# A change to a kernel

A Trainium2 kernel in Tile for eight cores. Each change is traced through the code before it is run; then its result is given, and at the end why.

## The reference

~~~python
import jax
import jax.numpy as jnp
from jax import lax
import numpy as np
D_MODEL = 1024
BATCH = 1
SEQ = 2048
DEPTH = 1
CHUNK = 64
N_META = 16
HEAD_DIM = 64
N_Q_HEADS = 16
N_KV_HEADS = 2
Q_PER_KV = N_Q_HEADS // N_KV_HEADS
ATTN_WIDTH = N_Q_HEADS * HEAD_DIM
KV_WIDTH = N_KV_HEADS * HEAD_DIM
WINDOW = 128
WINDOW_CHUNKS = WINDOW // CHUNK
ROT_DIM = HEAD_DIM // 4
ROPE_THETA = 500000.0
POOL_WINDOWS = (2, 4, 8, 16)
N_POOL_GROUPS = len(POOL_WINDOWS)
POOL_WIDTH = D_MODEL
POOL_GROUP_DIM = POOL_WIDTH // N_POOL_GROUPS
MIX_WIDTH = ATTN_WIDTH + POOL_WIDTH
SPLIT_SIZES = (ATTN_WIDTH, KV_WIDTH, KV_WIDTH, ATTN_WIDTH, POOL_WIDTH, POOL_WIDTH)
IN_WIDTH = sum(SPLIT_SIZES)
SPLIT_POINTS = tuple(int(s) for s in np.cumsum(SPLIT_SIZES)[:-1])
EPS = 1e-6
NEG_INF = -1e30
kernel_name = "hymba_swa_sink_pool_hybrid"
def rms_norm(x, gain):
    xf = x.astype(jnp.float32)
    y = xf * lax.rsqrt(jnp.mean(xf * xf, axis=-1, keepdims=True) + EPS)
    return (y * gain.astype(jnp.float32)).astype(x.dtype)
def partial_rotary(x, pos):
    half = ROT_DIM // 2
    inv_freq = ROPE_THETA ** (-jnp.arange(half, dtype=jnp.float32) * (2.0 / ROT_DIM))
    ang = pos.astype(jnp.float32)[:, None] * inv_freq[None, :]
    cos = jnp.cos(ang)[None, :, None, :]
    sin = jnp.sin(ang)[None, :, None, :]
    xr = x[..., :ROT_DIM].astype(jnp.float32)
    x1, x2 = xr[..., :half], xr[..., half:]
    rot = jnp.concatenate([x1 * cos - x2 * sin, x2 * cos + x1 * sin], axis=-1)
    return jnp.concatenate([rot.astype(x.dtype), x[..., ROT_DIM:]], axis=-1)
def sink_attention(q, k, v, valid, sinks):
    s = jnp.einsum("bnqhgd,bnkhd->bnhgqk", q, k, preferred_element_type=jnp.float32)
    s = s.astype(jnp.float32) * (HEAD_DIM ** -0.5)
    s = jnp.where(valid[None, :, None, None, None, :], s, NEG_INF)
    sink = sinks.astype(jnp.float32).reshape(N_KV_HEADS, Q_PER_KV)[None, None, :, :, None, None]
    m = jnp.maximum(jnp.max(s, axis=-1, keepdims=True), sink)
    p = jnp.exp(s - m)
    denom = jnp.sum(p, axis=-1, keepdims=True) + jnp.exp(sink - m)
    p = (p / denom).astype(v.dtype)
    return jnp.einsum("bnhgqk,bnkhd->bnqhgd", p, v)
def chunked_window_attention(q, k, v, sinks):
    b, L = q.shape[0], q.shape[1]
    n_chunks = (L - N_META) // CHUNK
    q = q.reshape(b, L, N_KV_HEADS, Q_PER_KV, HEAD_DIM)
    q_meta, q_real = q[:, :N_META], q[:, N_META:]
    k_meta, k_real = k[:, :N_META], k[:, N_META:]
    v_meta, v_real = v[:, :N_META], v[:, N_META:]
    o_meta = sink_attention(q_meta[:, None], k_meta[:, None], v_meta[:, None],
                            jnp.ones((1, N_META), dtype=bool), sinks)[:, 0]
    q_c = q_real.reshape(b, n_chunks, CHUNK, N_KV_HEADS, Q_PER_KV, HEAD_DIM)
    k_c = k_real.reshape(b, n_chunks, CHUNK, N_KV_HEADS, HEAD_DIM)
    v_c = v_real.reshape(b, n_chunks, CHUNK, N_KV_HEADS, HEAD_DIM)
    chunk_idx = jnp.arange(n_chunks)
    meta_shape = (b, n_chunks, N_META, N_KV_HEADS, HEAD_DIM)
    k_parts = [jnp.broadcast_to(k_meta[:, None], meta_shape)]
    v_parts = [jnp.broadcast_to(v_meta[:, None], meta_shape)]
    valid_parts = [jnp.ones((n_chunks, N_META), dtype=bool)]
    for shift in range(WINDOW_CHUNKS - 1, -1, -1):
        pad = ((0, 0), (shift, 0), (0, 0), (0, 0), (0, 0))
        k_parts.append(jnp.pad(k_c, pad)[:, :n_chunks])
        v_parts.append(jnp.pad(v_c, pad)[:, :n_chunks])
        valid_parts.append(jnp.broadcast_to((chunk_idx >= shift)[:, None], (n_chunks, CHUNK)))
    k_win = jnp.concatenate(k_parts, axis=2)
    v_win = jnp.concatenate(v_parts, axis=2)
    valid = jnp.concatenate(valid_parts, axis=1)
    o_real = sink_attention(q_c, k_win, v_win, valid, sinks)
    o_real = o_real.reshape(b, n_chunks * CHUNK, N_KV_HEADS, Q_PER_KV, HEAD_DIM)
    o = jnp.concatenate([o_meta, o_real], axis=1)
    return o.reshape(b, L, ATTN_WIDTH)
def multiscale_pool_mixer(u, w_pool, pool_scale):
    b, L = u.shape[0], u.shape[1]
    uf = u.astype(jnp.float32).reshape(b, L, N_POOL_GROUPS, POOL_GROUP_DIM)
    cs = jnp.pad(jnp.cumsum(uf, axis=1), ((0, 0), (1, 0), (0, 0), (0, 0)))
    t = jnp.arange(L)
    means = []
    for g, w in enumerate(POOL_WINDOWS):
        lo = jnp.maximum(t + 1 - w, 0)
        csg = cs[:, :, g]
        win_sum = csg[:, 1:] - csg[:, lo]
        count = (t + 1 - lo).astype(jnp.float32)[None, :, None]
        means.append(win_sum / count)
    pooled = jnp.stack(means, axis=2) - uf
    mixed = jnp.einsum("blgc,gcd->blgd", pooled, w_pool.astype(jnp.float32))
    return (mixed.reshape(b, L, POOL_WIDTH) * pool_scale.astype(jnp.float32)).astype(u.dtype)
def setup_float32(seed: int = 0) -> dict:
    key = jax.random.key(0)
    ks = jax.random.split(key, 9)
    f32 = jnp.float32
    x = jax.random.normal(ks[0], (BATCH, SEQ, D_MODEL), f32)
    meta_tokens = jax.random.normal(ks[1], (N_META, D_MODEL), f32)
    norm_gain = 1.0 + 0.02 * jax.random.normal(ks[2], (DEPTH, D_MODEL), f32)
    w_in = jax.random.normal(ks[3], (DEPTH, D_MODEL, IN_WIDTH), f32) * (D_MODEL ** -0.5)
    attn_sinks = jax.random.normal(ks[4], (DEPTH, N_Q_HEADS), f32)
    w_pool = jax.random.normal(ks[5], (DEPTH, N_POOL_GROUPS, POOL_GROUP_DIM, POOL_GROUP_DIM), f32) * (POOL_GROUP_DIM ** -0.5)
    pool_scale = 1.0 + 0.1 * jax.random.normal(ks[6], (DEPTH, POOL_WIDTH), f32)
    w_out = jax.random.normal(ks[7], (DEPTH, MIX_WIDTH, D_MODEL), f32) * (MIX_WIDTH ** -0.5)
    final_norm_gain = 1.0 + 0.02 * jax.random.normal(ks[8], (D_MODEL,), f32)
    return {"x": x, "meta_tokens": meta_tokens, "norm_gain": norm_gain, "w_in": w_in,
            "attn_sinks": attn_sinks, "w_pool": w_pool, "pool_scale": pool_scale,
            "w_out": w_out, "final_norm_gain": final_norm_gain}
def reference_float32(x, meta_tokens, norm_gain, w_in, attn_sinks, w_pool, pool_scale, w_out, final_norm_gain):
    b = x.shape[0]
    meta = jnp.broadcast_to(meta_tokens[None].astype(x.dtype), (b, N_META, D_MODEL))
    h = jnp.concatenate([meta, x], axis=1)
    L = h.shape[1]
    pos = jnp.arange(L, dtype=jnp.int32)
    for layer in range(DEPTH):
        z = rms_norm(h, norm_gain[layer])
        proj = jnp.einsum("bld,de->ble", z, w_in[layer])
        q, k, v, g_attn, u_pool, g_pool = jnp.split(proj, SPLIT_POINTS, axis=-1)
        q = partial_rotary(q.reshape(b, L, N_Q_HEADS, HEAD_DIM), pos)
        k = partial_rotary(k.reshape(b, L, N_KV_HEADS, HEAD_DIM), pos)
        v = v.reshape(b, L, N_KV_HEADS, HEAD_DIM)
        o_attn = chunked_window_attention(q, k, v, attn_sinks[layer])
        o_pool = multiscale_pool_mixer(u_pool, w_pool[layer], pool_scale[layer])
        gated = jnp.concatenate([jax.nn.silu(g_attn) * o_attn, jax.nn.silu(g_pool) * o_pool], axis=-1)
        h = h + jnp.einsum("ble,ed->bld", gated, w_out[layer])
    return rms_norm(h, final_norm_gain)[:, N_META:]
_drawn_inputs = setup_float32
def setup_float32(seed=0):
    import zlib
    import numpy as np
    out = dict(_drawn_inputs(seed))
    spreads = {}
    factors = {'meta_tokens': 2.77, 'norm_gain': 5.472, 'attn_sinks': 8.0, 'final_norm_gain': 2.996}
    for name, (base, spread) in spreads.items():
        noise = np.random.default_rng([zlib.crc32(name.encode()), seed]).standard_normal(out[name].shape)
        drawn = base * np.exp(spread * noise) if base else spread * noise
        out[name] = jnp.asarray(drawn.astype(out[name].dtype))
    for name, factor in factors.items():
        out[name] = (out[name] * factor).astype(out[name].dtype)
    return out
def setup_inputs():
    return {k: jnp.asarray(v).astype(jnp.bfloat16) for k, v in setup_float32(0).items()}
def reference(**inputs):
    out = reference_float32(**{k: v.astype(jnp.float32) for k, v in inputs.items()})
    return jax.tree.map(lambda v: v.astype(jnp.bfloat16), out)
~~~

## The kernel

This version passes the check below.

~~~python
import numpy as np
import ml_dtypes
from concourse import mybir, bass
from concourse.libnrt import PhysicalAddress
import concourse.libnrt as libnrt
BF = mybir.dt.bfloat16
F32 = mybir.dt.float32
ALU = mybir.AluOpType
ACTF = mybir.ActivationFunctionType
AX = mybir.AxisListType
E = mybir.EngineType
EPS = 1e-6
NC_ = 352
KH, KQ, KM = 0, 64, 320
ZH, ZQ, ZM, ZN = 0, 64, 320, 384
NS = 128
def input_shard_spec():
    return {}
def core_table():
    half = 8
    inv = 500000.0 ** (-np.arange(half, dtype=np.float64) * (2.0 / 16))
    tab = np.zeros((8, 128, 2 * NC_), np.float32)
    stab = np.zeros((8, 128, NS + 2), np.float32)
    for r in range(8):
        pos = np.zeros(NC_)
        pos[KQ:KM] = 16 + 256 * r + np.arange(256)
        pos[KH:KQ] = (16 + 256 * r - 64 + np.arange(64)) if r else np.arange(64) % 16
        pos[KM:KM + 16] = np.arange(16)
        ang = pos[None, :] * inv[:, None]
        C = np.ones((128, NC_))
        S = np.zeros((128, NC_))
        for kv in range(2):
            b = kv * 64
            C[b:b + 8] = np.cos(ang)
            C[b + 8:b + 16] = np.cos(ang)
            S[b:b + 8] = -np.sin(ang)
            S[b + 8:b + 16] = np.sin(ang)
        tab[r, :, 0:NC_] = C
        tab[r, :, NC_:2 * NC_] = S
        sel = np.zeros((128, NS))
        for j in range(64):
            sel[j if r else 64 + j % 16, j] = 1.0
        for j in range(16):
            for w in range(2):
                sel[64 + j, 64 + 32 * w + j] = 1.0
        stab[r, :, 0:NS] = sel
        stab[r, :, NS + 1] = 1.0
        if r == 0:
            stab[r, 0:64, NS] = -1e30
            stab[r, 0:64, NS + 1] = -3.0
    return tab.astype(ml_dtypes.bfloat16), stab.astype(ml_dtypes.bfloat16)
CW = {}
ROT = [i + 8 if i < 8 else (i - 8 if i < 16 else i) for i in range(32)]
def const_table():
    parts = []
    off = 0
    def add(name, arr):
        nonlocal off
        CW[name] = (off, arr.shape[1])
        off += arr.shape[1]
        parts.append(arr)
    p = np.arange(128)
    selm = np.zeros((128, 32))
    selm[:, 0:16] = 1.0
    add("selm", selm)
    mask8 = np.zeros((128, 8, 64))
    for pp in range(128):
        mask8[pp, pp % 8, :] = 1.0
    add("mask8", mask8.reshape(128, 512))
    for n in (32,):
        add(f"fold{n}", (p[:, None] % n == p[None, :n]).astype(np.float32))
    return np.concatenate(parts, axis=1).astype(ml_dtypes.bfloat16)
def target_of(arm, r0=0):
    return PhysicalAddress.from_phys(
        libnrt.logical_to_physical_core_id(arm.logical - arm.logical % 8 + r0, arm.node_id_4), node_id=arm.node_id_4
    )
def arrivals(arm):
    tot = 0
    for r in range(1, 8):
        a = target_of(arm, r)
        tot += bin(libnrt.get_dma_mask_from_physical(a.phys, arm.pa.phys)).count("1")
    return tot
def kernel(tc, ins, outs):
    nc = tc.nc
    out = outs[0]
    ctab = const_table()
    ptab, stab = core_table()
    cdram = nc.inline_tensor(ctab, name="const_tab")
    sdram = nc.inline_tensor(stab, name="sel_tab")
    pdram = nc.inline_tensor(ptab, name="core_tab")
    from contextlib import ExitStack
    with ExitStack() as st:
        sb = st.enter_context(tc.sbuf_pool(name="sb", bufs=1))
        wk = st.enter_context(tc.sbuf_pool(name="wk", bufs=2))
        psum = st.enter_context(tc.psum_pool(name="psum", bufs=4))
        psuml = st.enter_context(tc.psum_pool(name="psuml", bufs=4))
        def T(shape, dt, name, tag=None):
            return sb.tile(shape, dt, name=name, tag=tag) if tag else sb.tile(shape, dt, name=name)
        def PS(name, shape=(128, 512), dt=F32):
            return psum.tile(list(shape), dt, name=name, tag="ps")
        def PL(name, shape=(128, 512), dt=F32):
            return psuml.tile(list(shape), dt, name=name, tag="pl")
        st.enter_context(tc.manual_schedule(engines={E.PE, E.DVE, E.Activation, E.Pool}))
        x = ins["x"]
        win, wout, wpool = ins["w_in"], ins["w_out"], ins["w_pool"]
        pid = nc.sync.partition_id()
        xt = [T([128, 1024], BF, "xt0"), T([128, 1024], BF, "xt1"), T([128, 1024], BF, "xt2")]
        NCA = 0
        cst = T([128, ctab.shape[1]], BF, "cst")
        ident = T([128, 128], BF, "ident")
        ones = T([128, 128], BF, "ones")
        nc.vector.memset(ones[:], 1.0)
        pt = T([128, ptab.shape[2]], BF, "pt")
        st_ = T([128, stab.shape[2]], BF, "st_")
        def C(name):
            o, n = CW[name]
            return cst[:, o:o + n]
        def wcols(t, o, name, c0, n, eng=None, k0=0, k1=8):
            (eng or nc.sync).dma_start(out=t[:, k0:k1, o:o + n], in_=win[0, 128 * k0:128 * k1, c0:c0 + n].rearrange("(k p) n -> p k n", p=128))
        def wslab(name, c0, n):
            t = T([128, 8, n], BF, name, tag=name + "_")
            wcols(t, 0, name, c0, n)
            return t
        wq = [T([128, 8, 512], BF, f"wq{i}", tag=f"wq{i}_") for i in range(2)]
        wcols(wq[0], 0, "wq0", 0, 256, nc.scalar, 0, 5)
        nc.sync.dma_start(out=xt[0][:], in_=x[0, bass.ds(pid * 256, 128), :])
        gna = T([8, 128], BF, "gna")
        gps = T([8, 128], BF, "gps")
        nc.scalar.dma_start(out=gps[:], in_=ins["pool_scale"][0, :].rearrange("(k p) -> k p", p=128))
        nc.gpsimd.dma_start(out=gna[:], in_=ins["norm_gain"][0, :].rearrange("(k p) -> k p", p=128))
        nc.gpsimd.affine_select(out=ident[:], in_=ones[:], pattern=[[-1, 128]], compare_op=ALU.is_equal, fill=0.0, base=0, channel_multiplier=1)
        ident = ident[:]
        nc.sync.dma_start(out=xt[1][:], in_=x[0, bass.ds(pid * 256 + 128, 128), :])
        wcols(wq[0], 0, "wq0", 0, 256, None, 5, 8)
        nc.sync.dma_start(out=st_[:], in_=sdram[bass.ds(pid, 1), :, :].rearrange("o p f -> (o p) f"))
        nc.sync.dma_start(out=xt[2][0:64, :], in_=x[0, bass.ds((pid * 256 + 1984) % 2048, 64), :])
        nc.sync.dma_start(out=xt[2][64:80, :], in_=ins["meta_tokens"][:, :])
        wkv = wslab("wkv", 1024, 256)
        wcols(wq[0], 256, "wq0", 256, 256)
        nc.sync.dma_start(out=pt[:], in_=pdram[bass.ds(pid, 1), :, :].rearrange("o p f -> (o p) f"))
        wcols(wq[1], 0, "wq1", 512, 512)
        sk = T([128, 16], BF, "sk")
        nc.sync.dma_start(out=sk[:], in_=ins["attn_sinks"][0, :].partition_broadcast(128))
        wu = [wslab("wu0", 2304, 512), wslab("wu1", 2816, 512)]
        nc.sync.dma_start(out=cst[:, NCA:], in_=cdram[:, NCA:])
        wg = [wslab("wg0", 1280, 512), wslab("wg1", 1792, 512)]
        wgp = [wslab("wgp0", 3328, 512), wslab("wgp1", 3840, 512)]
        wp = T([128, 4, 2, 256], BF, "wp")
        nc.sync.dma_start(out=wp[:], in_=wpool[0].rearrange("g (k p) d -> p g k d", p=128))
        woa = T([128, 8, 1024], BF, "woa")
        wor = wout[0]
        nc.sync.dma_start(out=woa[:], in_=wor[0:1024, :].rearrange("(k p) n -> p k n", p=128))
        wop = [T([128, 4, 1024], BF, "wop0"), T([128, 4, 1024], BF, "wop1")]
        for hh in range(2):
            nc.sync.dma_start(out=wop[hh][:], in_=wor[1024 + 512 * hh:1536 + 512 * hh, :].rearrange("(k p) n -> p k n", p=128))
        PIECES = [(32 * i, 32) for i in range(8)]
        fgs = {32: T([128, 256], BF, "fgs32")}
        for g in range(4):
            nc.sync.dma_start(out=fgs[32][32 * g:32 * g + 32, :], in_=ins["final_norm_gain"][256 * g:256 * g + 256].partition_broadcast(32))
        xs = []
        for i, (r0, n) in enumerate(PIECES):
            xs.append(T([128, 256], BF, f"xs{i}"))
            nc.sync.dma_start(out=xs[i][:], in_=x[0, bass.ds(pid * 256 + r0, n), :].rearrange("n (g w) -> g n w", w=256))
        wz = T([128, 512], BF, "wz")
        nc.vector.memset(wz[:], 0.0)
        pwarm = PS("pwarm")
        def warm(n):
            for _ in range(n):
                nc.tensor.matmul(pwarm[:], wz[:, 0:128], wz[:], start=True, stop=True)
        warm(7)
        epst = T([128, 1], F32, "epst")
        nc.vector.memset(epst[:], EPS)
        mhalf = T([128, 1], F32, "mhalf")
        nc.vector.memset(mhalf[:], -0.5)
        zT = T([128, 8, ZN], BF, "zT", tag="zg")
        zN = T([128, 8, 272], BF, "zN")
        ss = T([128, 4], F32, "ss")
        sb2 = T([128, 4], F32, "sb2")
        rs = T([128, 4], F32, "rs")
        rsv = T([128, 4], F32, "rsv")
        nc.gpsimd.memset(rsv[:], 0.0)
        junk = T([128, 1024], BF, "junk")
        junkv = T([128, 512], BF, "junkv")
        gains = T([128, 16], F32, "gains")
        selw = st_[0:80, 0:NS]
        def stats_a(t):
            n = 80 if t == 2 else 128
            w = 1024 if t == 2 else 512
            nc.scalar.activation(junk[0:n, 0:w], xt[t][0:n, 0:w], ACTF.Square, scale=1.0 / 32, accum_out=ss[0:n, t:t + 1])
        def stats_v(t):
            n = 128
            nc.vector.scalar_tensor_tensor(junkv[0:n, 0:512], xt[t][0:n, 512:1024], 1.0 / 1024, xt[t][0:n, 512:1024], ALU.mult, ALU.mult, accum_out=sb2[0:n, t:t + 1])
        def rms(t):
            n = 80 if t == 2 else 128
            if t == 2:
                nc.vector.tensor_scalar(ss[0:n, t:t + 1], ss[0:n, t:t + 1], EPS, None, ALU.add)
            else:
                nc.vector.scalar_tensor_tensor(ss[0:n, t:t + 1], ss[0:n, t:t + 1], EPS, sb2[0:n, t:t + 1], ALU.add, ALU.add)
            nc.gpsimd.tensor_tensor(rs[0:n, t:t + 1], ss[0:n, t:t + 1], mhalf[0:n, :], ALU.pow)
        dhl = {}
        def diag(t):
            n = 80 if t == 2 else 128
            base = selw if t == 2 else ident
            dh = T([128, 128], BF, f"dh{t}")
            dl = T([128, 128], BF, f"dl{t}")
            nc.vector.tensor_scalar(dh[0:n, :], base, rs[0:n, t:t + 1], None, ALU.mult)
            nc.vector.scalar_tensor_tensor(dl[0:n, :], base, rs[0:n, t:t + 1], dh[0:n, :], ALU.mult, ALU.subtract)
            dhl[t] = (dh, dl)
        def flip(t):
            pf = PL if t else PS
            banks = [pf("pza", (128, 5, 128), BF) if t < 2 else pf("pza", (128, 4, 128)), pf("pzb", (128, 4, 128), BF if t < 2 else F32)]
            ka = 5 if t < 2 else 4
            for k in range(8):
                o = banks[0][:, k, :] if k < ka else banks[1][:, k - ka, :]
                xk = xt[t][0:80 if t == 2 else 128, k * 128:k * 128 + 128]
                if t == 2:
                    nc.tensor.matmul(o, xk, selw, start=True, stop=True)
                else:
                    nc.tensor.transpose(o, xk, ident)
            return banks, ka
        def dest(t, k0, k1):
            if t == 2:
                return zT[:, k0:k1, :].rearrange("p k (b c) -> p k b c", c=64)[:, :, 0:6:5, :]
            return zT[:, k0:k1, ZQ + t * 128:ZQ + t * 128 + 128]
        def evac(t, f):
            banks, ka = f
            for k0, k1 in ((0, ka),) if t == 2 else ((0, 2), (2, ka)):
                ga = gains[:, k0:k1].unsqueeze(2)
                src = banks[0][:, k0:k1, :]
                if t == 2:
                    ga = ga.unsqueeze(3).to_broadcast([128, ka, 2, 64])
                    src = src.rearrange("p k (b c) -> p k b c", c=64)
                else:
                    ga = ga.to_broadcast([128, k1 - k0, 128])
                nc.vector.tensor_tensor(dest(t, k0, k1), src, ga, ALU.mult)
            for k in range(ka, 8):
                src = banks[1][:, k - ka, :]
                if t == 2:
                    src = src.rearrange("p (b c) -> p b c", c=64)
                nc.scalar.mul(dest(t, k, k + 1).squeeze(1), src, gains[:, k:k + 1])
        nc.scalar.preload_act_table_set("natural_log_exp_and_others")
        stats_a(0)
        g16 = PL("g16", (128, 16), BF)
        nc.tensor.transpose(g16[:, 0:8], gna[:], ident[0:8, 0:8])
        nc.tensor.transpose(g16[:, 8:16], gps[:], ident[0:8, 0:8])
        nc.vector.tensor_copy(gains[:], g16[:])
        for g in range(4):
            nc.gpsimd.tensor_scalar(gains[:, 8 + 2 * g:10 + 2 * g], gains[:, 8 + 2 * g:10 + 2 * g], 0.5 / (2 << g), None, ALU.mult)
        stats_v(0)
        f0 = flip(0)
        evac(0, f0)
        rms(0)
        f1 = flip(1)
        evac(1, f1)
        diag(0)
        stats_a(1)
        stats_v(1)
        rms(1)
        qT = T([128, 8, 256], BF, "qT")
        qst = {}
        def proj_q(ip, mid=None, at=0):
            pq = (PL if ip == 1 else PS)("pq", (128, 2, 256))
            for s in range(2):
                m = 2 * ip + s
                for k in range(8):
                    if mid and 8 * s + k == at:
                        mid()
                    nc.tensor.matmul(pq[:, s, :], wq[m // 4][:, k, (m % 4) * 128:(m % 4) * 128 + 128], zT[:, k, ZQ:ZM], start=k == 0, stop=k == 7)
            qst[ip] = pq
        pq = PS("pq", (128, 2, 256))
        for c0 in (0, 128):
            for m in range(2):
                for k in range(8):
                    nc.tensor.matmul(pq[:, m, c0:c0 + 128], wq[0][:, k, m * 128:m * 128 + 128], zT[:, k, ZQ + c0:ZQ + c0 + 128], start=k == 0, stop=k == 7)
        qst[0] = pq
        f2 = flip(2)
        stats_a(2)
        rms(2)
        diag(1)
        evac(2, f2)
        diag(2)
        Ct, St = pt[:, 0:NC_], pt[:, NC_:2 * NC_]
        V = T([128, 5, 128], BF, "V")
        VC = T([128, 128], BF, "VC")
        pv = PS("pv", (128, 3, 128))
        def v_window(w):
            for k in range(8):
                nc.tensor.matmul(pv[:, w, :], zT[:, k, 128 * w:128 * w + 128], wkv[:, k, 128:256], start=k == 0, stop=k == 7)
        pk = PS("pk", (128, NC_))
        def k_cols(c0, n):
            for k in range(8):
                nc.tensor.matmul(pk[:, c0:c0 + n], wkv[:, k, 0:128], zT[:, k, c0:c0 + n], start=k == 0, stop=k == 7)
        v_window(1)
        k_cols(KQ, 256)
        R = T([128, ZN], F32, "R")
        def r_rows():
            pR = PL("pR", (128, 256))
            for t in (0, 1):
                for i, d in enumerate(dhl[t]):
                    nc.tensor.matmul(pR[:, 128 * t:128 * t + 128], ones, d[:], start=i == 0, stop=i == 1)
            nc.scalar.copy(R[:, ZQ:ZM], pR[:])
        r_rows()
        def halo():
            for c0, n in ((KH, 64), (KM, 32)):
                k_cols(c0, n)
            v_window(0)
            pR2 = PL("pR2", (128, 128))
            for i, d in enumerate(dhl[2]):
                nc.tensor.matmul(pR2[:], ones[0:80, :], d[0:80, :], start=i == 0, stop=i == 1)
            nc.scalar.copy(R[:].rearrange("p (b c) -> p b c", c=64)[:, 0:6:5, :], pR2[:].rearrange("p (b c) -> p b c", c=64))
            v_window(2)
        proj_q(1, halo, 8)
        kraw = T([128, NC_], BF, "kraw")
        nc.gpsimd.tensor_copy(rsv[0:64, 0:1], rs[0:64, 2:3])
        nc.gpsimd.tensor_copy(rsv[64:128, 0:1], rs[0:64, 0:1])
        nc.gpsimd.tensor_copy(rsv[0:64, 1:2], rs[64:128, 0:1])
        nc.gpsimd.tensor_copy(rsv[64:128, 1:2], rs[0:64, 1:2])
        nc.gpsimd.tensor_copy(rsv[0:64, 2:3], rs[64:128, 1:2])
        nc.gpsimd.tensor_copy(rsv[64:80, 2:3], rs[64:80, 2:3])
        nc.gpsimd.tensor_copy(rsv[96:112, 2:3], rs[64:80, 2:3])
        for w, dst in ((0, V[:, 0, :]), (1, V[:, 2, :]), (2, VC[:])):
            nc.scalar.mul(dst, pv[:, w, :], rsv[:, w:w + 1])
        def z_norm(kk):
            nc.gpsimd.tensor_tensor(zN[:, kk:kk + 2, 16:272], zT[:, kk:kk + 2, ZQ:ZM], R[:, ZQ:ZM].unsqueeze(1).to_broadcast([128, 2, 256]), ALU.mult)
        def z_halo():
            nc.gpsimd.tensor_tensor(zN[:, :, 0:16], zT[:, :, ZQ - 16:ZQ], R[:, ZQ - 16:ZQ].unsqueeze(1).to_broadcast([128, 8, 16]), ALU.mult)
        kt1 = T([128, NC_], BF, "kt1")
        def swap(dst, src):
            nc.vector.stream_shuffle(dst.bitcast(F32), src.bitcast(F32), ROT)
        def v_shift():
            nc.scalar.copy(V[0:64, 1, :], V[64:128, 0, :])
            nc.scalar.copy(V[64:128, 1, :], V[0:64, 2, :])
            nc.scalar.copy(V[0:64, 3, :], V[64:128, 2, :])
            nc.scalar.copy(V[64:128, 3, :], VC[0:64, :])
            nc.scalar.copy(V[64:128, 4, :], VC[64:128, :])
            nc.scalar.copy(V[0:64, 4, :], VC[64:128, :])
        kd = T([128, 2, NC_], BF, "kd")
        ksw = T([128, NC_], BF, "ksw")
        kt2 = T([128, NC_], BF, "kt2")
        def add_k():
            for kv in range(2):
                b = 64 * kv
                nc.vector.tensor_tensor(kd[b:b + 64, kv, :], kt1[b:b + 64, :], kt2[b:b + 64, :], ALU.add)
            nc.scalar.copy(kd[64:128, 0, :], kd[0:64, 0, :])
            nc.scalar.copy(kd[0:64, 1, :], kd[64:128, 1, :])
        Cq = Ct[:, KQ:KM].unsqueeze(1).to_broadcast([128, 2, 256])
        Sq = St[:, KQ:KM].unsqueeze(1).to_broadcast([128, 2, 256])
        def raw_q(ip):
            pq = qst[ip]
            qraw = wk.tile([128, 2, 256], BF, name="qraw")
            nc.vector.tensor_tensor(qraw[:], pq[:], R[:, ZQ:ZM].unsqueeze(1).to_broadcast([128, 2, 256]), ALU.mult)
            qst[ip] = qraw
        def cos_q(ip):
            qraw = qst[ip]
            q1 = wk.tile([128, 2, 544], BF, name="q1", tag="f0")[:, :, 0:256]
            (nc.vector if ip < 2 else nc.gpsimd).tensor_tensor(q1, qraw[:], Cq, ALU.mult)
            qst[ip] = (qraw, q1)
        q2s = {}
        def sw_q(ip):
            qraw = qst[ip][0]
            qsw = wk.tile([128, 2, 256], BF, name="qsw")
            swap(qsw[:].rearrange("p a b -> p (a b)"), qraw[:].rearrange("p a b -> p (a b)"))
            q2s[ip] = qsw
        def rot_mul(ip):
            q2 = wk.tile([128, 2, 544], BF, name="q2", tag="f1")[:, :, 0:256]
            nc.vector.tensor_tensor(q2, q2s[ip][:], Sq, ALU.mult)
            q2s[ip] = q2
        def rot_add(ip):
            nc.vector.tensor_tensor(qT[:, 2 * ip:2 * ip + 2, :], qst[ip][1], q2s[ip], ALU.add)
        z_norm(0)
        z_norm(2)
        z_norm(4)
        z_norm(6)
        z_halo()
        raw_q(0)
        cos_q(0)
        sw_q(0)
        rot_mul(0)
        nc.vector.tensor_tensor(kraw[:], pk[:], R[:, 0:NC_], ALU.mult)
        rot_add(0)
        swap(ksw[:], kraw[:])
        nc.vector.tensor_tensor(kt1[:], kraw[:], Ct, ALU.mult)
        nc.vector.tensor_tensor(kt2[:], ksw[:], St, ALU.mult)
        add_k()
        raw_q(1)
        cos_q(1)
        sw_q(1)
        rot_mul(1)
        rot_add(1)
        v_shift()
        proj_q(2)
        raw_q(2)
        nM = T([128, 4, 32], BF, "nM")
        nc.gpsimd.memset(nM[:], 0.0)
        skn = T([128, 2, 2, 2, 4], F32, "skn")
        for hp in range(2):
            for cp in range(2):
                nc.gpsimd.tensor_scalar(skn[:, :, hp, cp, :], sk[:, hp::2].rearrange("p (a b) -> p a b", a=2), -1.0, None, ALU.mult)
        biasm = T([128, 1], F32, "biasm")
        nc.gpsimd.tensor_copy(biasm[:], st_[:, NS:NS + 1])
        cm = T([128, 1], F32, "cm")
        nc.gpsimd.tensor_copy(cm[:], st_[:, NS + 1:NS + 2])
        pooled = T([128, 8, 256], BF, "pooled")
        us = {}
        u_tiles = st.enter_context(tc.sbuf_pool(name="up", bufs=4))
        def u_half(g, s):
            if s == 0:
                us[g] = u_tiles.tile([128, 2, 272], BF, name="u")
            u = us[g]
            m = 2 * g + s
            pu = (PL if g == 3 else PS)("pu", (128, 272))
            c0 = 16 - (2 << g)
            for k in range(8):
                nc.tensor.matmul(pu[:, c0:272], wu[m // 4][:, k, (m % 4) * 128:(m % 4) * 128 + 128], zN[:, k, c0:272], start=k == 0, stop=k == 7)
            if m in (0, 1, 2):
                nc.scalar.copy(u[:, s, c0:272], pu[:, c0:272])
            else:
                nc.vector.tensor_copy(u[:, s, c0:272], pu[:, c0:272])
        def u_pool(g):
            u = us[g]
            po = pooled[:, 2 * g:2 * g + 2, :]
            if g == 0:
                nc.gpsimd.tensor_tensor(po, u[:, :, 15:271], u[:, :, 16:272], ALU.subtract)
                return
            cur, lo = u, 16 - (2 << g)
            for lev in range(g + 1):
                sh = 1 << lev
                nxt = wk.tile([128, 2, 272], F32, name=f"w{lev}", tag=f"f{lev % 2}")
                lo2 = lo + sh
                nc.gpsimd.tensor_tensor(nxt[:, :, lo2:272], cur[:, :, lo2:272], cur[:, :, lo2 - sh:272 - sh], ALU.add)
                cur, lo = nxt, lo2
            def finish():
                nc.vector.scalar_tensor_tensor(po, u[:, :, 16:272], -float(2 << g), cur[:, :, 16:272], ALU.mult, ALU.add)
            return finish
        gate = T([128, 16, 256], BF, "gate")
        last_th = [None]
        th_pool = st.enter_context(tc.sbuf_pool(name="thp", bufs=4))
        def gate_pair(m0):
            pg = (PL if m0 == 0 else PS)("pg", (128, 2, 256))
            for s in range(2):
                m = m0 + s
                w = (wg if m < 8 else wgp)[(m % 8) // 4]
                for k in range(8):
                    nc.tensor.matmul(pg[:, s, :], w[:, k, (m % 4) * 128:(m % 4) * 128 + 128], zN[:, k, 16:272], start=k == 0, stop=k == 7)
            th = th_pool.tile([128, 2, 256], BF, name="th", tag="th")
            last_th[0] = th
            def gate_out():
                nc.scalar.activation(th[:], pg[:], ACTF.Tanh, scale=0.5)
                nc.vector.scalar_tensor_tensor(gate[:, m0:m0 + 2, :], th[:], 1.0, pg[:], ALU.add, ALU.mult)
            return gate_out
        mask8 = C("mask8").rearrange("p (a b) -> p a b", a=8)
        HS = [128, 2, 2, 2, 4]
        Mm, Mt, MS, nb, Lw, Lm, es = [T(HS, F32, n) for n in ("Mm", "Mt", "MS", "nb", "Lw", "Lm", "es")]
        dm = T([128, 2, 2, 8, 16], F32, "dm")
        je = T([128, 128], BF, "je")
        def meta_max(kv):
            psm = [PS("psm", (128, 2, 4, 16)) for _ in range(2)]
            for mm in range(4):
                for cp in range(2):
                    for par in range(2):
                        c = 2 * cp + par
                        for hp in range(2):
                            b = 64 * hp
                            nc.tensor.matmul(psm[hp][64 * par:64 * par + 64, cp, mm, :], qT[b:b + 64, 4 * kv + mm, 64 * c:64 * c + 64], kd[b:b + 64, kv, KM:KM + 16], start=True, stop=True)
            return psm
        def meta_red(kv, psm):
            for hp in range(2):
                src = psm[hp][:].rearrange("p a b c -> p (a b) c")
                if kv == 0:
                    nc.scalar.copy(dm[:, kv, hp], src)
                else:
                    nc.vector.tensor_copy(dm[:, kv, hp], src)
            for hp in range(2):
                nc.vector.tensor_reduce(Mt[:, kv, hp], dm[:, kv, hp], AX.X, ALU.max)
        def meta_cap(kv):
            nc.vector.scalar_tensor_tensor(MS[:, kv], Mt[:, kv], -0.125, skn[:, kv], ALU.mult, ALU.min)
        def row_scores(kv, cp):
            ps_ = [(PS if kv and cp else PL)("psr", (128, 4, 128)) for _ in range(2)]
            for mm in range(4):
                m = kv * 4 + mm
                for par in range(2):
                    c = 2 * cp + par
                    for hp in range(2):
                        b = 64 * hp
                        nc.tensor.matmul(ps_[hp][64 * par:64 * par + 64, mm, :], qT[b:b + 64, m, 64 * c:64 * c + 64], kd[b:b + 64, kv, KH + 64 * c:KH + 64 * c + 128], start=True, stop=True)
            def red(hps=(0, 1)):
                for hp in hps:
                    nc.vector.tensor_reduce(Mm[:, kv, hp, cp], ps_[hp][:], AX.X, ALU.max)
            def off():
                nc.vector.scalar_tensor_tensor(nb[:, kv, :, cp], Mm[:, kv, :, cp], -0.125, MS[:, kv, :, cp], ALU.mult, ALU.min)
            def exps(hps=(0, 1)):
                for hp in hps:
                    for mm in range(4):
                        nc.scalar.activation(je[:], ps_[hp][:, mm, :], ACTF.Exp, bias=nb[:, kv, hp, cp, mm:mm + 1], scale=0.125, accum_out=Lw[:, kv, hp, cp, mm:mm + 1])
            return red, off, exps
        def meta_d(kv):
            for hp in range(2):
                nc.vector.scalar_tensor_tensor(dm[:, kv, hp], dm[:, kv, hp], 0.125, nb[:, kv, hp].rearrange("p a b -> p (a b)").unsqueeze(2).to_broadcast([128, 8, 16]), ALU.mult, ALU.add)
        cos_q(2)
        sw_q(2)
        row = {}
        def rows(kv):
            psm = meta_max(kv)
            for cp in range(2):
                row[kv, cp] = row_scores(kv, cp)
            return psm
        proj_q(3, lambda: row.update(psm=rows(0)), 10)
        meta_red(0, row["psm"])
        red, off, exps0 = row[0, 0]
        red()
        meta_cap(0)
        off()
        rot_mul(2)
        u_half(0, 0)
        exps0((0,))
        raw_q(3)
        cos_q(3)
        rot_add(2)
        u_half(0, 1)
        exps0((1,))
        red, off, exps1 = row[0, 1]
        red()
        sw_q(3)
        off()
        rot_mul(3)
        u_half(1, 0)
        exps1()
        u_half(1, 1)
        rot_add(3)
        u_pool(0)
        u1 = u_pool(1)
        u_half(2, 0)
        meta_red(1, rows(1))
        red, off, exps0 = row[1, 0]
        red()
        meta_cap(1)
        off()
        exps0()
        u_half(2, 1)
        red, off, exps1 = row[1, 1]
        red((0,))
        u2 = u_pool(2)
        u_half(3, 0)
        red((1,))
        u_half(3, 1)
        off()
        exps1()
        meta_d(0)
        meta_d(1)
        nc.vector.tensor_tensor(es[:], nb[:], skn[:], ALU.subtract)
        u1()
        u3 = u_pool(3)
        nc.scalar.activation(dm[:], dm[:], ACTF.Exp)
        nc.scalar.activation(es[:], es[:], ACTF.Exp)
        early = [gate_pair(m) for m in (0, 2, 4, 6)]
        nc.vector.tensor_reduce(Lm[:].rearrange("p a b c d -> p (a b c d)"), dm[:].rearrange("p a b c d -> p (a b c) d"), AX.X, ALU.add)
        c0 = [t[:].rearrange("p a b c d -> p (a b) c d")[:, :, 0, :] for t in (Lw, Lm)]
        c1 = [t[:].rearrange("p a b c d -> p (a b) c d")[:, :, 1, :] for t in (Lw, Lm)]
        nc.vector.scalar_tensor_tensor(c0[0], c0[1], cm[:], c0[0], ALU.mult, ALU.add)
        nc.vector.tensor_tensor(c1[0], c1[1], c1[0], ALU.add)
        nc.vector.tensor_tensor(Lw[:], Lw[:], es[:], ALU.add)
        nc.scalar.activation(Lw[:], Lw[:], ACTF.Ln, scale=2.0)
        nc.vector.tensor_tensor(nb[:], nb[:], Lw[:], ALU.subtract)
        for kv in range(2):
            nbj = nb[:, kv].rearrange("p a b c -> p (a b) c")
            nc.vector.tensor_scalar(nM[:, :, 4 * kv:4 * kv + 4], nbj, 8.0, None, ALU.mult)
            nc.vector.scalar_tensor_tensor(nM[:, :, 8 + 4 * kv:12 + 4 * kv], nbj, 8.0, nM[:, :, 4 * kv:4 * kv + 4], ALU.mult, ALU.subtract)
        early[0]()
        early[1]()
        pnm = PL("pnm", (128, 128), BF)
        nc.tensor.transpose(pnm[:], nM[:].rearrange("p a b -> p (a b)"), ident)
        bd = [T([128, 8, 64], BF, f"bd{par}") for par in range(2)]
        for par in range(2):
            nc.vector.tensor_tensor(bd[par][:], pnm[:, par * 64:par * 64 + 64].unsqueeze(1).to_broadcast([128, 8, 64]), mask8, ALU.mult)
        early[2]()
        early[3]()
        PT = T([128, 4, 2, 8, 64], BF, "PT")
        PTm = T([128, 2, 8, 64], BF, "PTm")
        selm = C("selm")
        def key_scores(par):
            pst = {}
            for cp in range(2):
                for kv in range(2):
                    for hp in range(2):
                        c = 2 * cp + par
                        b = 64 * hp
                        if kv == 0:
                            pst[cp, hp] = PL("pst", (128, 8, 64))
                        nc.tensor.matmul(pst[cp, hp][:, 4 * kv:4 * kv + 4, :], kd[b:b + 64, kv, KH + 64 * c:KH + 64 * c + 128], qT[b:b + 64, 4 * kv:4 * kv + 4, 64 * c:64 * c + 64], start=kv == 0, stop=False, skip_group_check=True)
            for cp in range(2):
                for hp in range(2):
                    j = 2 * hp + cp
                    nc.tensor.matmul(pst[cp, hp][:], ones[32 * j:32 * j + 32, :], bd[par][32 * j:32 * j + 32, :, :], start=False, stop=True, skip_group_check=True)
            for cp in range(2):
                for hp in range(2):
                    c = 2 * cp + par
                    bias = biasm[:] if c == 0 else 0.0
                    nc.scalar.activation(PT[:, c, hp, :, :], pst[cp, hp][:], ACTF.Exp, bias=bias, scale=0.125)
        def meta_scores():
            pstm = [PS("pstm", (128, 8, 64)) for _ in range(2)]
            for c in range(4):
                for hp in range(2):
                    j = 2 * hp + c // 2
                    nc.tensor.matmul(pstm[hp][32 * c:32 * c + 32, :, :], selm[32 * j:32 * j + 32, :], bd[c % 2][32 * j:32 * j + 32, :, :], start=True, stop=False, skip_group_check=True)
            for kv in range(2):
                for c in range(4):
                    for hp in range(2):
                        b = 64 * hp
                        nc.tensor.matmul(pstm[hp][32 * c:32 * c + 32, 4 * kv:4 * kv + 4, :], kd[b:b + 64, kv, KM:KM + 32], qT[b:b + 64, 4 * kv:4 * kv + 4, 64 * c:64 * c + 64], start=False, stop=kv == 1, skip_group_check=True)
            for hp in range(2):
                nc.scalar.activation(PTm[:, hp, :, :], pstm[hp][:], ACTF.Exp, scale=0.125)
        gate_pair(8)()
        key_scores(0)
        u2()
        gate_pair(10)()
        key_scores(1)
        meta_scores()
        u3()
        gate_pair(12)()
        gated = T([128, 16, 256], BF, "gated", tag="zg")
        def values(cs):
            po = {c: PL("po", (128, 8, 64)) for c in cs}
            for c in cs:
                for kv in range(2):
                    for hp in range(2):
                        nc.tensor.matmul(po[c][64 * hp:64 * hp + 64, 4 * kv:4 * kv + 4, :], V[:, c, 64 * kv:64 * kv + 64], PT[:, c, hp, 4 * kv:4 * kv + 4, :], start=kv == 0, stop=False, skip_group_check=True)
            for kv in range(2):
                for hp in range(2):
                    for c in cs:
                        nc.tensor.matmul(po[c][64 * hp:64 * hp + 64, 4 * kv:4 * kv + 4, :], V[32 * c:32 * c + 32, 4, 64 * kv:64 * kv + 64], PTm[32 * c:32 * c + 32, hp, 4 * kv:4 * kv + 4, :], start=False, stop=kv == 1, skip_group_check=True)
            def out_of(c):
                nc.vector.tensor_tensor(gated[:, 0:8, 64 * c:64 * c + 64], po[c][:], gate[:, 0:8, 64 * c:64 * c + 64], ALU.mult)
            return out_of
        def pool_mix(g):
            pm = PS("pm", (128, 2, 256))
            for dh in range(2):
                for k in range(2):
                    nc.tensor.matmul(pm[:, dh, :], wp[:, g, k, dh * 128:dh * 128 + 128], pooled[:, 2 * g + k, :], start=k == 0, stop=k == 1)
            for dh in range(2):
                m = 2 * g + dh
                if g < 2:
                    ms = wk.tile([128, 2, 272], F32, name="ms", tag=f"f{dh}")[:, 0, 0:256]
                    nc.scalar.mul(ms, pm[:, dh, :], gains[:, 8 + m:9 + m])
                    nc.gpsimd.tensor_tensor(gated[:, 8 + m, :], ms, gate[:, 8 + m, :], ALU.mult)
                    continue
                nc.vector.scalar_tensor_tensor(gated[:, 8 + m, :], pm[:, dh, :], gains[:, 8 + m:9 + m], gate[:, 8 + m, :], ALU.mult, ALU.mult)
        pool_mix(0)
        pool_mix(1)
        gate_pair(14)()
        pool_mix(2)
        pool_mix(3)
        vo = values((0, 1, 2, 3))
        for c in range(4):
            vo(c)
        sqd = T([128, 1], F32, "sqd")
        nc.scalar.activation(sqd[:], last_th[0][:, 0, 0:1], ACTF.Sqrt, bias=epst[:], scale=0.0)
        def wo(k):
            return woa[:, k, :] if k < 8 else wop[(k - 8) // 4][:, (k - 8) % 4, :]
        fold = {}
        for n in (32,):
            fold[n] = T([128, n], F32, f"fold{n}")
            nc.vector.tensor_copy(fold[n][:], C(f"fold{n}"))
        lnd = []
        for tag in ("wq0_", "wq1_", "wu0_", "wu1_"):
            lp = T([128, 2, 8, 256], BF, "landp_" + tag, tag=tag)
            lnd += [lp[:, 0], lp[:, 1]]
        def post_a(i, pp):
            r0, n = PIECES[i]
            w = 8 * n
            hi = wk.tile([128, w], F32, name=f"hi{n}")
            si = wk.tile([128, 1], F32, name="si")
            if i == len(PIECES) - 1:
                hi = pp
            else:
                nc.vector.tensor_tensor(hi[:], pp[:], xs[i][:], ALU.add)
            nc.scalar.activation(junkv[:, 0:w], hi[:], ACTF.Square, scale=1.0 / 32, accum_out=si[:])
            if i == len(PIECES) - 1:
                nc.vector.tensor_tensor(hf[:], pp[:], fgs[n][:], ALU.mult)
            return hi, si
        def post_b(i, hi, si):
            n = PIECES[i][1]
            psi = PS("psi", (128, 1))
            for g in range(128 // n):
                nc.tensor.matmul(psi[n * g:n * g + n, :], fold[n][:, 0:n], si[:], start=True, stop=True)
            rj = wk.tile([128, 1], F32, name="rj")
            ri = wk.tile([128, 1], F32, name="ri")
            nc.scalar.activation(ri[:], psi[:], ACTF.Sqrt, bias=epst[:])
            nc.vector.reciprocal(rj[:], ri[:])
            if i == len(PIECES) - 1:
                nc.vector.tensor_scalar(lnd[i][:, 0, :], hf[:], rj[:], None, ALU.mult)
            else:
                nc.vector.scalar_tensor_tensor(lnd[i][:, 0, :], hi[:], rj[:], fgs[n][:], ALU.mult, ALU.mult)
        hf = T([128, 256], F32, "hf")
        prev = None
        for i, (r0, n) in enumerate(PIECES):
            w = 8 * n
            pp = PS("pp", (128, w))
            last = i == len(PIECES) - 1
            if last:
                for g in range(128 // n):
                    nc.tensor.matmul(pp[n * g:n * g + n, :], ident[:, r0 - 128:r0 - 128 + n], xt[1][:, g * w:g * w + w], start=True, stop=False, skip_group_check=True)
            order = [(j + 8) % 16 for j in range(16)] if i == 0 else range(16)
            for j, k in enumerate(order):
                if prev and j == 9:
                    post_b(*prev)
                for g in range(128 // n):
                    nc.tensor.matmul(pp[n * g:n * g + n, :], gated[:, k, r0:r0 + n], wo(k)[:, g * w:g * w + w], start=j == 0 and not last, stop=j == 15, skip_group_check=True)
            prev = (i,) + post_a(i, pp)
        post_b(*prev)
        r0, n = PIECES[-1]
        w = 8 * n
        out8 = out[0].rearrange("(s r) c -> r s c", s=8)
        nc.scalar.dma_start(out=out8[r0:r0 + n, 0, :].rearrange("n (g w) -> g n w", w=w), in_=lnd[-1][:, 0, :])
        allnd = [l[:, 1:8, :] for l in lnd]
        with tc.collective(replica_groups=[list(range(8))], shared_outs=allnd, sems=len(PIECES)) as cc:
            for i, (r0, n) in enumerate(PIECES):
                w = 8 * n
                for arm in tc.SwitchCoreId([E.Pool, E.SP], n=128):
                    r = arm.logical % 8
                    if r == 0:
                        if i == 0:
                            cc.wait_entry_barrier(synchronizes=allnd)
                        cc.wait_inc(cc.sems[i], arrivals(arm), acquire=[allnd[i]])
                        end = i == len(PIECES) - 1
                        for g in range(128 // n):
                            if end:
                                (nc.gpsimd if g == 1 else nc.sync).dma_start(out=out8[r0:r0 + n, 1:8, w * g:w * g + w], in_=lnd[i][n * g:n * g + n, 1:8, :])
                            else:
                                (nc.sync if g < 2 else nc.gpsimd).dma_start(out=out8[r0:r0 + n, :, w * g:w * g + w], in_=lnd[i][n * g:n * g + n, :, :])
                    else:
                        tgt = target_of(arm)
                        cc.remote_dma(
                            lnd[i][:, r, :], lnd[i][:, 0, :], remote_sem=cc.sems[i], pid=tgt.pnc, routing_id=tgt.rid,
                            dma_engine_mask=libnrt.get_dma_mask_from_physical(arm.pa.phys, tgt.phys),
                        )
~~~

## The check

Each version is built for the chip and then run in the instruction-level simulator with its race detector on. The run must end, and the outputs must be finite and agree with the reference within bounds. A version can fail by a data race, a semaphore race, a deadlock, NaN or inf, wrong values, a read of memory that it has not written, or a refusal by the build. The simulator fills memory that was never written with NaN and refuses most reads of bytes that still belong to an earlier tile. Tile gives a tile its slot at its first write; tiles of one tag take their slots in the order in which the code first writes them, while other ready work may be reordered; a deadlock over slots is found when the kernel is built.

## Change 1, to the kernel above

~~~diff
--- before.py
+++ after.py
@@ -269,9 +269,9 @@
             qst[ip] = pq
         pq = PS("pq", (128, 2, 256))
         for c0 in (0, 128):
-            for m in range(2):
-                for k in range(8):
-                    nc.tensor.matmul(pq[:, m, c0:c0 + 128], wq[0][:, k, m * 128:m * 128 + 128], zT[:, k, ZQ + c0:ZQ + c0 + 128], start=k == 0, stop=k == 7)
+            for k in (0, 1, 5, 2, 3, 4, 6, 7):
+                for m in range(2):
+                    nc.tensor.matmul(pq[:, m, c0:c0 + 128], wq[0][:, k, m * 128:m * 128 + 128], zT[:, k, ZQ + c0:ZQ + c0 + 128], start=k == 0, stop=k == 7, skip_group_check=True)
         qst[0] = pq
         f2 = flip(2)
         stats_a(2)
~~~

### Trace

1. The diff has one hunk, in the first query projection.
   - The `for m` and `for k` loops swap.
   - k now runs in the order 0, 1, 5, 2, 3, 4, 6, 7.
   - `skip_group_check=True` is added.
   - It touches `pq` (tag "ps", (128, 2, 256) F32), `wq[0]` columns 0 to 255 and `zT` columns 64 to 319. No tile, tag, semaphore or shape is added.

2. Operands of the new order. Does k=5 read anything not yet written?
   - `wq[0]` slices 0 to 4 come from the `nc.scalar` DMA, and 5 to 7 from `wcols(wq[0], 0, "wq0", 0, 256, None, 5, 8)`.
   - `zT` k 0 to 4 is written by the vector part of `evac`, and 5 to 7 by `nc.scalar.mul`. Both `evac(0, f0)` and `evac(1, f1)` stand before the loop.
   - Those writers are issued earlier and Tile adds the waits. No writer depends on this projection, so the early k=5 creates neither an unwritten read nor a cycle. Closed by the two `evac` lines.

3. Coverage of k. The tuple holds 0 to 7 once each. `start=k == 0` falls on the first position and `stop=k == 7` on the last. Each (m, c0) pair still gets eight matmuls, 32 in all. The order of summation by itself only changes fp32 rounding.

4. Bank layout of `pq`. One partition holds 2 × 256 × 4 = 2048 bytes, exactly one bank. m=0 occupies fp32 columns 0 to 255 and m=1 columns 256 to 511. Each output spans 128 partitions, so all four quadrants are written. Both m therefore share bank and quadrants.

5. Does the start for m=1 disturb the group still open for m=0? The Trainium skill's PSUM page states that a first matmul clears the written bits of the whole 2 KiB bank over the quadrants written, whichever bytes it writes. It adds that a second such flag in an open group's bank makes the first group's next matmul overwrite its partial sum, with no error raised. By hand, c0=0:
   - k=0, m=0, start: bits of the bank cleared; columns 0 to 127 get P0 and their bits are set.
   - k=0, m=1, start: bits of the bank cleared again, columns 0 to 127 included; columns 256 to 383 get their product and bits.
   - k=1, m=0, no start: bits of 0 to 127 are clear, so P1 overwrites P0 and sets the bits.
   - k=1, m=1, no start: bits of 256 to 383 are set, so it adds.
   - k=5 (third trip) through k=7: both add.
   
   The m=0 result is P1 + P5 + P2 + P3 + P4 + P6 + P7, and P0 is lost. The m=1 result is complete.

6. Second pass, c0=128. The m=0 start at k=0 clears the bank, but the c0=0 columns are finished and keep their data. Columns 128 to 255 then lose P0 in the same way when m=1 starts at columns 384 to 511. All 256 local queries of m=0 are affected, on every core.

7. In the old order, group m=0 ran k=0 to 7 to its stop before m=1 started, so no clear fell on an open group. Could the builder refuse the interleaving? The new `skip_group_check=True` asks for the group check to be skipped, and the other matmul operands are unchanged. Nothing printed points to a refusal.

8. Is the clearing consistent with the rest of the code? `key_scores` starts only at `kv == 0` and writes the kv=1 columns without a start. That needs the first start to have cleared the whole bank's bits, so the kernel itself rests on bank-wide clearing.

9. Does a later line restore P0? `qst[0] = pq`, then `raw_q(0)` multiplies by `R` and `rot_add(0)` writes `qT[:, 0:2, :]`. Nothing adds the missing product. Slice 0 of `qT` holds heads 0 and 1, each now missing 128 of 1024 contraction terms, about a third of its rms.

10. Size of the effect. `norm_gain` is scaled by 5.472, so q and k entries are near 5.5 and scaled scores have a spread near 30. The softmax is sharp, and losing an eighth of the contraction moves scores by about 10, changing which keys win. Two of 16 heads then feed wrong rows through `gated` and `woa` into every output row; a deviation of several percent to over ten percent is plausible.

11. Could NaN come first? `row_scores`, `meta_max` and `key_scores` all read the same wrong `qT`, so the offsets in `nb` match the scores and the exponentials stay bounded. The values remain finite. PE writes run in program order and `pq` readers wait as before, so no race appears.

12. Forecast: the certain fault is the bit clear by the m=1 start at k=0, which drops the k=0 product of m=0 on every schedule. The run should end with finite outputs that differ from the reference beyond the bounds.

Verdict before the run: it gives wrong values (chance of passing: 3 in 100).

### Result

The version gave wrong values.

~~~text
AssertionError: relative error 2.333487e-01 > 2e-2
assert 0.23334869077637757 < 0.02
~~~

## Trying a fix

Steps 5 and 6 found it: the relative error 2.333487e-01, against the bound 2e-2, comes from the m=1 start at k=0 in both passes. A repair must leave one start per pass, on m=0, which is issued first.

~~~diff
--- before.py
+++ after.py
@@ -272,5 +272,5 @@
             for k in (0, 1, 5, 2, 3, 4, 6, 7):
                 for m in range(2):
-                    nc.tensor.matmul(pq[:, m, c0:c0 + 128], wq[0][:, k, m * 128:m * 128 + 128], zT[:, k, ZQ + c0:ZQ + c0 + 128], start=k == 0, stop=k == 7, skip_group_check=True)
+                    nc.tensor.matmul(pq[:, m, c0:c0 + 128], wq[0][:, k, m * 128:m * 128 + 128], zT[:, k, ZQ + c0:ZQ + c0 + 128], start=k == 0 and m == 0, stop=k == 7, skip_group_check=True)
         qst[0] = pq
         f2 = flip(2)
~~~

The m=0 start clears the bits of the whole bank, so the first m=1 matmul overwrites its own columns and sets their bits; every later product adds. The c0=128 start finds the first pass finished and keeps its data. `key_scores` already rests on this pattern with `start=kv == 0`. The k order, tiles and waits stay. The remaining risk is a second fault hidden by the wrong values, and it looks small. Chance of passing: 96 in 100.

The patched version passed the check.

The patched version passed, which confirms that dropping the m=1 start cures the fault; it was not run on a chip. The k order, the interleaving and `skip_group_check=True` all stay, no order is added, and no other place needs the mend. One statement is too strong: "A repair must leave one start per pass". A single start before both passes would also serve, since the four groups use disjoint columns.

## Why change 1 failed

The deciding rule is on the PSUM page of the Trainium skill: a starting matmul clears the written bits of the whole bank over the quadrants it writes, and a later matmul without a start overwrites where the bit is clear. Before the change each group reached its stop before the next one started. A chip would be harmed too: the page records this loss as measured on trn2, with no error raised.

The trace in hindsight. The forecast was right, and steps 4, 5 and 6 decided it; they hold when recounted.

Step 10's size was an estimate, "several percent to over ten percent"; the result settles it at about 23 percent. Step 7 left open whether the builder might refuse the interleaving; the run reached the comparison, so it did not, and the patched version keeps the interleaving and passes. Step 11's expectation of finite values fits a failure reported as relative error. How the error is spread over the output rows was not measured.

To carry over. When a loop swap interleaves accumulation groups that share a PSUM bank and quadrants, check that no group starts while another is open there, for instance by letting only the first matmul issued there start, and that the groups use disjoint columns. A start on each group drops what the open groups have already summed.
